# A change to a kernel

A Trainium2 kernel in raw Bass. Each change is traced through the code before it is run; then its result is given, and at the end why.

## The inputs

From the reference program:

~~~python
D_MODEL = 1024
BATCH = 1
SEQ = 512
DEPTH = 2
N_META = 16
NORM_EPS = 1e-6
SSM_D_INNER = 2 * D_MODEL
SSM_HEAD_DIM = 64
SSM_HEADS = SSM_D_INNER // SSM_HEAD_DIM
SSM_GROUPS = 4
SSM_HEADS_PER_GROUP = SSM_HEADS // SSM_GROUPS
SSM_STATE = 128
SSM_CONV = 4
SSM_CHUNK = 256
SSM_CONV_DIM = SSM_D_INNER + 2 * SSM_GROUPS * SSM_STATE
SSM_IN_DIM = SSM_D_INNER + SSM_CONV_DIM + SSM_HEADS
SB_HEAD_DIM = 64
SB_HEADS = D_MODEL // SB_HEAD_DIM
SB_WIDTH = SB_HEADS * SB_HEAD_DIM
SB_Q_BLOCK = 128
D_FF = 256 * ((8 * D_MODEL // 3 + 255) // 256)
FFN_CONV = 3
CHUNK = 64
LEFT_CHUNKS = 8
BAND = LEFT_CHUNKS + 1
ATTN_HEAD_DIM = 64
ATTN_HEADS = D_MODEL // ATTN_HEAD_DIM
MAX_REL = 256
DN_HEAD_DIM = 128
DN_HEADS = D_MODEL // DN_HEAD_DIM
DN_WIDTH = DN_HEADS * DN_HEAD_DIM
CONV_K = 4
D_FF_2 = 4 * D_MODEL
EPS = 1e-6
N_MIXERS = 2
N_ATTN_LAYERS = (DEPTH + 1) // 2
N_DN_LAYERS = DEPTH // 2
_drawn_inputs = setup_inputs
def setup_inputs(seed=0):
    out = dict(first_inputs(seed))
    for name, value in second_inputs(seed + 1).items():
        if name != "x":
            out[name + "_2"] = value
    return out
def setup_inputs(seed=0):
    import zlib
    import numpy as np
    out = dict(_drawn_inputs(seed))
    spreads = {}
    factors = {'kv_norm': 4.79,
     'sb_norm': 8.0,
     'ffn_norm': 2.884,
     'ffn_conv_b': 2.796,
     'attn_norm_2': 8.0,
     'attn_rel_bias_2': 4.111,
     'dn_norm_2': 3.619,
     'dn_head_norm_2': 6.276,
     'mlp_norm_2': 3.118,
     'final_norm_2': 2.872}
    for name, (base, spread) in spreads.items():
        noise = np.random.default_rng([zlib.crc32(name.encode()), seed]).standard_normal(out[name].shape)
        drawn = base * np.exp(spread * noise) if base else spread * noise
        out[name] = jnp.asarray(drawn.astype(out[name].dtype))
    for name, factor in factors.items():
        out[name] = (out[name] * factor).astype(out[name].dtype)
    return out
~~~

## The kernel

This version passes the check below. Parts that the changes do not touch are left out, as marked.

~~~python
from contextlib import ExitStack
import concourse.bass as bass
from concourse import mybir
F32 = mybir.dt.float32
F32R = mybir.dt.float32r
ACT = mybir.ActivationFunctionType
ALU = mybir.AluOpType
AX = mybir.AxisListType.X
P = 128
D = 1024
KT = D // P
META = 16
SEQ = 512
LA = META + SEQ
ROW = 576
# ... lines 16 to 41 left out
N_CONST = 11 * P + LA
# ... lines 43 to 66 left out
LBLK = [(128 * i, min(P, LA - 128 * i), LA - 128 * i) for i in range(5)]
LOFF = [0, 528, 928, 1200, 1344]
LT_IN = SEQ + 4
LPK = 1360
LBANK = [[(0, 0, 0, 256), (1, 0, 256, 272)], [(2, 0, 128, 400)], [(3, 0, 256, 272)],
         [(3, 272, 384, 144)], [(3, 416, 512, 16)]]
SBANK = [[(0, 0, 0, 416), (1, 400, 416, 112)], [(1, 0, 128, 400)], [(2, 0, 256, 272)],
         [(2, 272, 384, 144)], [(2, 416, 512, 16)]]
def build_program(nc, slabs, params, x_in, rel_in, consts_in, out):
    ctx = ExitStack()
    with ctx:
        sems = {}
        def S(name):
            if name not in sems:
                sems[name] = ctx.enter_context(nc.semaphore(name))
            return sems[name]
        cursor = [(nc.sbuf_base + 63) // 64 * 64]
        def place(name, shape, dt=F32, at=None):
            size = 4
            for n in shape[1:]:
                size *= n
            if at is None:
                at = cursor[0]
                cursor[0] += (size + 31) // 32 * 32
            return nc.alloc_sbuf_tensor_at(name, shape, dt, offset=at), at
# ... lines 92 to 99 stand in the diff
        A_SIZE = 2 * KT * ROW * 4
        w_raw, W0 = place("w_raw", [P, RING, D])
        w_low = sb("w_low", RING, D, dt=F32R, at=W0)
        w_high = sb("w_high", RING, D, dt=F32R)
        mh, M0 = padded("mid_hi", KT, F32R)
        ml, M1 = padded("mid_lo", KT, F32R)
        X, X0 = place("mix_x", [P, 16, LA])
        B, B0 = place("mix_b", [P, 5, D])
        z_t, _ = padded("z_t", XT, at=M0)
        bc_t = sb("bc_t", 8, LA, at=B0)
        hg_hi, _ = padded("hg_hi", XT, F32R, M0)
        hg_lo = sb("hg_lo", XT, LA, dt=F32R, at=X0)
        v_tmp, _ = padded("v_tmp", KT, at=M0)
        zd_t, _ = padded("zd_t", KT, at=M1)
        rstd = sb("rstd", LA)
        rvar, RVAR_AT = place("rvar", [P, LA])
        sqa, SQA_AT = place("sqa", [P, LA])
        sqb, SQB_AT = place("sqb", [P, LA])
        eps_col = sb("eps", 1)
        join_gain = sb("join_gain", KT)
        par = sb("par", N_PARAM)
        cst, CST_AT = place("consts", [P, N_CONST])
        ident = cst[:, 0:P]
        neg_ones = cst[:, P:2 * P]
        neg_tri = cst[:, 2 * P:3 * P]
        causal = cst[:, 3 * P:4 * P]
        levels = cst[:, 4 * P:11 * P].rearrange("p (k n) -> p k n", k=7)
        ones = cst[:, 11 * P:N_CONST]
# ... lines 128 to 132 left out
        C_SIZE = nc.sbuf_usable_end - C0
        ps = ctx.enter_context(nc.psum_tensor("ps", [P, 8, 512], F32))
        def scratch(prefix, start, size):
            at = [start]
            def take(name, *shape, dt=F32):
                at[0] = (at[0] + 31) // 32 * 32
                n = 4
                for s in shape:
                    n *= s
                at[0] += n
                assert at[0] <= start + size, (prefix, name, at[0] - start - size)
                return sb(prefix + name, *shape, dt=dt, at=at[0] - n)
            return take
# ... lines 146 to 161 left out
        def slab_hi(act, s, i=0):
            n = s + AHEAD
            act.wait_ge(S(f"w_loaded{n % RING}"), 16 * (n // RING + 1) + 16 * i)
            act.activation(w_high[:, n % RING, :], w_raw[:, n % RING, :], ACT.Copy).then_inc(S("w_hi"), 1)
        def slab_lo(dve, s, i=0):
            n = s + AHEAD
            dve.wait_ge(S("w_hi"), n + 1 + 4 * i)
            dve.tensor_tensor(w_low[:, n % RING, :], w_raw[:, n % RING, :],
                              w_high[:, n % RING, :].bitcast(F32), ALU.subtract).then_inc(S("w_lo"), 1)
# ... lines 171 to 220 left out
        def blocks_pe(pe, s, bank, hi, lo, b0, b1, k0, start, stop, T=LA):
# ... lines 222 to 258 left out
        def conv_taps(dve, name, j, i, width, wcol, conv0, T, skip=0):
            src, acc = pad[:, j % 2, :], cacc[:, j % 2, 0:T]
            off = 4 - width + skip
            dve.wait_ge(S("tile_taken"), taken(name, j, i))
            dve.tensor_scalar(acc, src[:, off:off + T], wcol(0), None, ALU.mult).then_inc(S("conv"), 1)
            for k in range(1, width):
                dve.wait_ge(S("conv"), conv0 + width * j + k + width * 4 * i)
                dve.scalar_tensor_tensor(acc, src[:, off + k:off + k + T], wcol(k), acc,
# ... lines 267 to 271 left out
        def split_hi(act, n, xi, kt, gain, T, gk=0):
            sem, v = after_residual(n, kt)
            act.wait_ge(sem, v)
            act.activation(xh[:, kt, 0:T], hv(kt, T), ACT.Copy, scale=gain_col(gain, gk + kt))\
               .then_inc(S("x_hi"), 1)
        def split_lo(dve, xi, kt, gain, T, gk=0):
            dve.wait_ge(S("x_hi"), KT * xi + kt + 1)
            dve.scalar_tensor_tensor(xl[:, kt, 0:T], hv(kt, T), gain_col(gain, gk + kt),
                                     xh[:, kt, 0:T].bitcast(F32), ALU.mult, ALU.subtract).then_inc(S("x_lo"), 1)
# ... lines 281 to 313 left out
        def residual_act(act, name, T, n=None, split=None, join=False, first=0):
            s0, kgs = SLAB0[name], KGS[name]
            for u in range(KT):
# ... lines 317 to 326 left out
                elif n == 9:
# ... lines 328 to 333 left out
                    act.activation(hv(u, T), hv(u, T), ACT.Copy, scale=col("final_norm_2", u)).then_inc(S("y_gain"), 1)
# ... lines 335 to 349 left out
        def stats_pe(pe, n, T):
# ... lines 351 to 353 left out
            for k, (c, m) in enumerate(halves(T)):
                mm = pe.matmul(ps[:, 4 + k, 0:m], ones[:, 0:P], sqa[:, c:c + m], start=True, stop=n < 9)
            if n == 9:
                pe.wait_ge(S("squares"), 8 * (stat_no(n) + 1))
                mm = pe.matmul(ps[:, 4, 0:T], ones[:, 0:P], square_of(KT - 1)[:, 0:T], start=False, stop=True)
# ... lines 359 to 371 left out
        def ffn_pe(pe, layer, n, xi):
            pair = 0
            T, TD = ffn_tokens(layer)
            for r, k in enumerate(FFN_ROUNDS):
                gemm(pe, f"ffn{layer}_up{r}", xh, xl, T, ready=(S("x_lo"), KT * xi) if r == 0 else None,
# ... lines 377 to 379 left out
        def ffn_dve(dve, layer, n, split):
# ... lines 381 to 384 left out
            for r, k in enumerate(FFN_ROUNDS):
# ... lines 386 to 389 left out
                def hid_lo(q, i):
                    dve.wait_ge(S("mid_hi"), mid0 + q + 1 + 2 * i)
                    dve.tensor_tensor(tile_of(ml, q + 2 * i, TD), t1[:, q, 0:TD], tile_of(mh, q + 2 * i, TD).bitcast(F32),
                                      ALU.subtract).then_inc(S("mid_lo"), 1)
# ... lines 394 to 414 left out
        def ffn_act(act, layer, n, n_next, split):
# ... lines 416 to 419 left out
            for r, k in enumerate(FFN_ROUNDS):
# ... lines 421 to 425 left out
                def body(j, i):
# ... lines 427 to 433 left out
                    else:
                        act.wait_ge(S("hidden"), g0 + q + 1 + 2 * i)
                        act.activation(tile_of(mh, q + 2 * i, TD), t1[:, q, 0:TD], ACT.Copy).then_inc(S("mid_hi"), 1)
# ... lines 437 to 439 left out
        def mlp_pe(pe, layer, n, xi):
            for r in range(MT // KT):
                gemm(pe, f"mlp{layer}_up{r}", xh, xl, SEQ, ready=(S("x_lo"), KT * xi) if r == 0 else None,
                     norm=n if r == 0 else None)
                gemm(pe, f"mlp{layer}_down{r}", mh, ml, SEQ, ready=(S("mid_lo"), MID0[f"mlp{layer}"] + KT * r))
        def mlp_dve(dve, layer, n, split):
            stats_dve(dve, n)
            for r in range(MT // KT):
                name = f"mlp{layer}_up{r}"
                mid0, u0 = MID0[f"mlp{layer}"] + KT * r, 32 * layer + KT * r
                def hid_lo(j, i):
                    dve.wait_ge(S("mid_hi"), mid0 + j + 1 + 4 * i)
                    dve.wait_ge(S("squared"), u0 + j + 1 + 4 * i)
                    dve.tensor_tensor(ml[:, bass.ds(j + 4 * i, 1), 0:SEQ].rearrange("p a t -> p (a t)"),
                                      t2[:, j % 2, 0:SEQ],
                                      mh[:, bass.ds(j + 4 * i, 1), 0:SEQ].rearrange("p a t -> p (a t)").bitcast(F32),
                                      ALU.subtract).then_inc(S("mid_lo"), 1)
# ... lines 457 to 546 left out
        take = scratch("ssd_", PAD_AT, nc.sbuf_usable_end - PAD_AT)
        dec = take("decay", 4, SEQ)
        cbm = take("cb", 2, SEQ)
        gsq1 = take("gsq1", LA)
        take = scratch("ssdc_", C0, C_SIZE)
        a_two = take("a_two", LA, dt=F32R)
        sel_r = take("sel", P, dt=F32R)
        later_r = take("later", P, dt=F32R)
        dt_in = take("dt_in", LA)
        ext = sb("ssdc_ext", SSM_HEADS, META, at=C0 + (LA + 2 * P) * 4)
        take = scratch("ssda_", A0, A_SIZE)
        x_tok = take("x_tok", 2, 5, 512)
        st_t = take("state", 2, 3, 512)
        pick2 = take("pick2", 2, P, dt=F32R)
        take = scratch("ssdb_", B0 + 8 * LA * 4, 5 * D * 4 - 8 * LA * 4)
        a_tok = take("a_tok", 5, SSM_HEADS)
        a_neg = take("a_neg", 4, SSM_HEADS)
        nega = take("nega", 1)
        pick_r = take("pick", SSM_HEADS, dt=F32R)
        w_tok = take("w_tok", 3, SSM_HEADS)
        e_tot = take("e_tot", 2, SSM_HEADS)
        cbx = take("cb_ext", GROUPS, META)
        cbc = take("cb_corner", GROUPS, META)
        into = sb("ssd_into", 2, LA - P, at=CST_AT + 4 * 4 * P)
        corner = sb("ssd_corner", SSM_HEADS, META, at=RVAR_AT)
# ... lines 572 to 579 left out
        CHUNK = ((0, P), (P, P), (2 * P, P), (3 * P, P + META))
# ... lines 581 to 589 left out
        def packed(i, t):
            return LOFF[i] + t - LBLK[i][0]
# ... lines 592 to 607 left out
        def ssd_pe(pe):
            gemm(pe, "dt", xh, xl, LA, ready=(S("x_lo"), 0), norm=0)
# ... lines 610 to 615 left out
            def rows_to_tokens():
                for g in range(GROUPS):
                    pe.matmul(ps[:, 6, 320 + META * g:336 + META * g], bc_t[:, g, 384:SEQ], bc_t[:, GROUPS + g, SEQ:LA],
                              start=True, stop=True)
                for g in range(GROUPS):
                    pe.matmul(ps[0:META, 6, 384 + META * g:400 + META * g], bc_t[:, g, SEQ:LA],
# ... lines 622 to 624 left out
                for i, (s0, n, _) in enumerate(LBLK):
                    pe.transpose(ps[0:n, 7, 32 * i:32 * i + 32], source_rows[:, s0:s0 + n], ident[R32, R32])
                pe.matmul(ps[:, 6, 160:256], ones[R32, 0:P], end_rows.rearrange("p c h -> p (c h)"), start=True, stop=True)
                mm = pe.matmul(ps[:, 5, :], ones[R32, 0:P], last_rows.rearrange("p h t -> p (h t)"), start=True, stop=True)
                mm.then_inc(S("ssd_rows_t"), 1)
            def bcast(hh):
# ... lines 631 to 633 left out
                pe.matmul(ps[:, b0, :], pick, a_two[:, 0:SEQ], start=True, stop=False, skip_group_check=True)
                mm = pe.matmul(ps[:, b0, :].rearrange("p (a t) -> p a t", a=4), sel_r[:],
                               later_r[:].rearrange("p (a t) -> p a t", a=1).to_broadcast((P, 4, P)),
                               start=False, stop=True, skip_group_check=True)
# ... lines 638 to 644 left out
            def prep(g, k):
# ... lines 646 to 648 left out
                if k == CB:
                    for s0, n, _ in LBLK[:4]:
                        mm = pe.matmul(ps[:, b, s0:s0 + P], bc_t[:, g, s0:s0 + P], bc_t[:, GROUPS + g, s0:s0 + P],
                                       start=True, stop=True)
                elif k == BT:
                    for c in range(3):
                        mm = pe.transpose(ps[:, b, P * c:P * c + P], bc_t[:, g, P * c:P * c + P], ident[:])
                elif k < U:
                    s0, n, _ = LBLK[k - X_T]
# ... lines 658 to 664 left out
            def y_pair(p):
# ... lines 666 to 672 left out
                for i in range(4):
                    for po, d, hh in both:
                        pe.matmul(ps[po:po + 64, Y_BANK, P * i:P * i + P], x_tok[:, g % 2, i, d:d + 64],
                                  dec[:, hh % 4, P * i:P * i + P], start=True, stop=True, skip_group_check=True)
                for po, d, hh in both:
                    pe.matmul(ps[po:po + 64, Y_BANK + 1, 0:META], x_tok[:, g % 2, 3, d:d + 64], ext[:, hh, :],
                              start=True, stop=False, skip_group_check=True)
                for po, d, hh in both:
                    pe.matmul(ps[po:po + 64, Y_BANK + 1, 0:META], x_tok[0:META, g % 2, 4, d:d + 64], corner[0:META, hh, :],
                              start=False, stop=True, skip_group_check=True)
                if p % 4 == 0:
                    pe.wait_ge(S("ssd_prep_taken"), PREPS * (g + 1))
                for c in range(3):
                    t0, n = CHUNK[c + 1]
                    mm = pe.matmul(ps[:, Y_BANK + 1, META + t0 - P:META + t0 - P + n], st_t[:, g % 2, c, f:f + P],
                                   bc_t[:, GROUPS + g, t0:t0 + n], start=True, stop=True, skip_group_check=True)
                mm.then_inc(S("ssd_y"), 1)
            def group_sum(g, b0):
                pe.wait_ge(S("ssd_gsq"), 7 * (g + 1))
                for k, (c, m) in enumerate(halves(LA)):
                    mm = pe.matmul(ps[:, b0 + k, 0:m], ones[:, 0:P], gsq[g % 2][:, c:c + m], start=True, stop=True)
# ... lines 694 to 760 left out
        def ssd_act(act):
# ... lines 762 to 778 left out
            def factors():
# ... lines 780 to 782 left out
                v = corner[0:META, :, :]
# ... lines 784 to 792 left out
            def pick_pair(p):
                op = act.activation(pick2[:, p % 2, :].rearrange("p (a n) -> p a n", a=2),
                                    pick_r[:, 2 * p:2 * p + 2].rearrange("p (a o) -> p a o", o=1).to_broadcast((P, 2, 64)),
                                    ACT.Copy)
# ... lines 797 to 813 left out
            def group_hi(g, f):
                t = 4 * g + f
                act.wait_ge(S("hg_full"), t + 1)
                act.activation(hg_hi[:, t, :], X[:, t, :], ACT.Copy).then_inc(S("hg_hi"), 1)
            def take_prep(g, k):
# ... lines 819 to 822 left out
                elif k == BT:
                    dst, src = bc_t[:, g, 0:3 * P], ps[:, b, 0:3 * P]
                elif k < U:
                    n = LBLK[k - X_T][1]
# ... lines 827 to 829 left out
                act.activation(dst, src, ACT.Copy).then_inc(S("ssd_prep_taken"), 1)
# ... lines 831 to 838 left out
            for j in range(XT):
                if j:
                    slab_hi(act, Z0 + j)
                if j == 2:
# ... lines 843 to 845 left out
                    for rows, k in ((R32, 0), (R_LO, SSM_HEADS), (R_NONE, 0)):
                        act.activation(pick_r[rows, :], ident[rows, k:k + SSM_HEADS], ACT.Copy)
                    act.activation(sel_r[:], ident, ACT.Copy).then_inc(S("ssd_split"), 1)
                if j == 7:
                    act.wait_ge(S("ssd_scan"), 1)
                    act.activation(a_two[R2, :], a_rows[R2, :], ACT.Copy)
# ... lines 852 to 904 left out
        def ssd_dve(dve):
# ... lines 906 to 919 left out
            def decay_rows():
# ... lines 921 to 926 left out
                for t0, n in CHUNK:
                    op = dve.tensor_tensor_scan(a_rows[R2, t0:t0 + n], ones[R2, 0:n], row_u[:, t0:t0 + n], 0.0,
                                                ALU.mult, ALU.add)
                op.then_inc(S("ssd_scan"), 1)
                dve.tensor_scalar(a_two[R_NONE, :], ones[R_NONE, 0:1].to_broadcast((P - 2 * SSM_HEADS, LA)), 0.0, None,
                                  ALU.mult)
                dve.tensor_scalar(ln_rows, dt_rows[R32, :], 1e-37, None, ALU.max)
                dve.tensor_scalar(later_r[:], causal, 1.0, BIG, ALU.subtract, ALU.mult).then_inc(S("ssd_split"), 1)
# ... lines 935 to 938 left out
                dve.tensor_tensor(last_rows, head.rearrange("p (h o) -> p h o", o=1).to_broadcast((SSM_HEADS, SSM_HEADS, META)),
                                  a_rows[R32, SEQ:LA].rearrange("p (o t) -> p o t", o=1)
                                  .to_broadcast((SSM_HEADS, SSM_HEADS, META)), ALU.mult).then_inc(S("ssd_scan"), 1)
            def source():
                dve.wait_ge(S("ssd_split"), 3)
                dve.tensor_tensor(source_rows, a_rows[R32, :], ln_rows, ALU.subtract)
                dve.tensor_tensor(a_two[R_LO, :], a_rows[R_LO, :], a_two[R_LO, :].bitcast(F32), ALU.subtract)\
                   .then_inc(S("ssd_split"), 1)
            def tokens():
                dve.wait_ge(S("ssd_rows_t"), 1)
                dve.tensor_copy(a_tok[:, 0:4, :].rearrange("p a b -> p (a b)"), ps[:, 7, 0:128])
                dve.tensor_copy(a_tok[0:META, 4, :], ps[0:META, 7, 128:160]).then_inc(S("ssd_tok"), 1)
                dve.tensor_copy(cbx[:].rearrange("p g t -> p (g t)"), ps[:, 6, 320:384])
                dve.tensor_copy(cbc[0:META, :, :].rearrange("p g t -> p (g t)"), ps[0:META, 6, 384:448])
                dve.tensor_copy(e_tot[:].rearrange("p c h -> p (c h)"), ps[:, 6, 192:256])
                dve.wait_ge(S("ssd_tok"), 1)
                dve.tensor_tensor(w_tok[:].rearrange("p c h -> p (c h)"), ps[:, 6, 160:256],
                                  a_tok[:, 0:3, :].rearrange("p c h -> p (c h)"), ALU.subtract)
                for t, n, i in ((ext, P, 3), (corner, META, 4)):
                    dve.tensor_tensor(t[0:n, :, :], ps[0:n, 5, :].rearrange("p (h t) -> p h t", h=SSM_HEADS),
                                      a_tok[0:n, i, :].rearrange("p (h o) -> p h o", o=1)
                                      .to_broadcast((n, SSM_HEADS, META)), ALU.subtract)
                dve.tensor_scalar(a_neg[:], a_tok[:, 0:4, :], -1.0, None, ALU.mult).then_inc(S("ssd_tok"), 1)
                dve.wait_ge(S("ssd_tok"), 2)
                dve.tensor_tensor(corner[0:META, :, :], corner[0:META, :, :],
                                  later_r[0:META, 0:META].bitcast(F32).rearrange("p (o t) -> p o t", o=1)
                                  .to_broadcast((META, SSM_HEADS, META)), ALU.add).then_inc(S("ssd_tok"), 1)
            def corners():
                dve.wait_ge(S("ssd_split"), 5)
                for t, cb, n in ((ext, cbx, P), (corner, cbc, META)):
                    for g in range(GROUPS):
                        v = t[0:n, HPG * g:HPG * g + HPG, :]
                        dve.tensor_tensor(v, v, cb[0:n, g, :].rearrange("p (o t) -> p o t", o=1)
                                          .to_broadcast((n, HPG, META)), ALU.mult)
# ... lines 973 to 989 left out
            def take_y(p):
# ... lines 991 to 995 left out
                dve.tensor_tensor(into[:, p % 2, :], ps[:, Y_BANK + 1, META:META + LA - P], into[:, p % 2, :], ALU.mult)\
# ... lines 997 to 1010 left out
            def group_lo(g, f):
                t = 4 * g + f
                dve.wait_ge(S("hg_hi"), t + 1)
                dve.tensor_tensor(hg_lo[:, t, :], X[:, t, :], hg_hi[:, t, :].bitcast(F32),
                                  ALU.subtract).then_inc(S("hg_lo"), 1)
# ... lines 1016 to 1071 left out
            for w in range(SSM_HEADS - FIRST_OUT, 4 * KT):
# ... lines 1073 to 1078 left out
                elif w == 19:
# ... lines 1080 to 1083 left out
                elif w == 20:
                    group_lo(last, 2)
                    group_lo(last, 3)
                elif w > 3 * KT:
# ... lines 1088 to 1113 left out
                more = g + 1 < GROUPS
                if more:
                    for c in range(3):
                        weigh(g + 1, c)
                for f in (1, 2, 3):
                    add_square(g, f)
            pool.wait_ge(S("ssd_gsum"), GROUPS)
            stats_pool(pool, 1, LA)
        take = scratch("sb_", PAD_AT, nc.sbuf_usable_end - PAD_AT)
        sp_t = take("softplus", 3, LPK)
# ... lines 1124 to 1137 stand in the diff
        SB_PARTS = [((4, 3, 2), ((4, 2, 416, 512, 16), (3, 2, 272, 384, 144), (2, 2, 0, 256, 272)),
                     ((P, 2, 0, LOFF[2], 416), (META, 2, 416, LOFF[4], 16)),
                     ((P, LOFF[2], LOFF[4]), (META, LOFF[4], LPK))),
                    ((1,), ((1, 1, 0, 128, 400), (0, 1, 400, 416, 112)),
                     ((P, 1, 0, LOFF[1], 400), (P, 1, 400, 416, 112)), ((P, 416, LOFF[2]),)),
                    ((0,), ((0, 0, 0, 0, 416),), ((P, 0, 0, 0, 416),), ((P, 0, 416),))]
        NH = 16
        SV, TV0 = SLAB0["vq"], TILE0["vq"]
        def sb_base(hh):
            return 2 + 3 * (hh % 2)
# ... lines 1148 to 1163 left out
        def sb_pe(pe):
            gemm(pe, "k", xh, xl, LA, ready=(S("x_lo"), 16), norm=2)
            def v_half(f, half, bank):
                s = SV + 2 * f
                if half == 0:
# ... lines 1169 to 1171 left out
                    elif f > 1:
# ... lines 1173 to 1178 left out
            def q_half(f, half, bank):
                s = SV + 2 * f + 1
                if half == 0:
# ... lines 1182 to 1186 left out
                    pe.wait_ge(S("x_lo"), 32)
# ... lines 1188 to 1190 left out
            def v_transposes(f):
                pe.wait_ge(S("tile_taken"), 2 + v_tile(f) + 1)
                for i, (s0, n, _) in enumerate(LBLK):
                    mm = pe.transpose(ps[0:n, vt_bank(f) + i // 4, P * (i % 4):P * (i % 4) + P], X[:, 15, s0:s0 + n], ident[:])
                mm.then_inc(S("sb_vt"), 1)
            def logits(hh):
# ... lines 1197 to 1203 left out
                def block(i, piece, start):
                    s0, n, _ = LBLK[i]
                    bk, c, t, m = SBANK[i][piece]
# ... lines 1207 to 1212 left out
                    return pe.matmul(ps[0:n, b0 + bk, c:c + m], k, q, start=start, stop=True, skip_group_check=True)
                block(3, 0, True)
                block(1, 0, True).then_inc(S("block1"), 1)
                block(4, 0, False).then_inc(S("sb_block4"), 1)
                block(0, 0, True)
                pe.wait_ge(S("sb_block4"), hh + 1)
                block(2, 0, False).then_inc(S("sb_logits"), 1)
                pe.wait_ge(S("block1"), hh + 1)
                block(0, 1, False).then_inc(S("sb_logits"), 1)
            def subtract_sums(hh):
# ... lines 1223 to 1246 stand in the diff
                    pe.wait_ge(S("tile_taken"), 2 + q_tile(p + 2) + 1)
                elif p == 6:
                    pe.wait_ge(S("tile_taken"), 2 + TILE0["sb_out0"] + 3)
                else:
                    pe.wait_ge(S("sb_min"), 3 * 15 + 3)
                for k, (blocks, _, _, _) in enumerate(SB_PARTS):
                    pe.wait_ge(S("sb_w"), 3 * (2 * p + 1) + k + 1)
                    for i in blocks:
                        s0 = LBLK[i][0]
                        for bk, c, l0, m in O_PIECES:
                            t = max(l0, s0)
                            if t < l0 + m:
                                for z in range(2):
                                    hh = 2 * p + z
                                    mm = pe.matmul(ps[64 * z:64 * z + 64, o_bank(p) + bk, c + t - l0:c + m],
                                                   B[:, i, 64 * hh:64 * hh + 64],
                                                   sp_t[:, hh % 3, packed(i, t):packed(i, t) + l0 + m - t],
                                                   start=(bk, i) in ((1, 4), (0, 1)), stop=i == 0, skip_group_check=True)
# ... lines 1265 to 1273 left out
            def out_early(u):
                if u == 0:
                    pe.wait_ge(S("sb_o"), 6)
                elif u == 3:
                    pe.wait_ge(S("sb_o"), 7)
                elif u == 4:
# ... lines 1280 to 1325 left out
        def sb_act(act):
            stats_act(act, 2, LA)
            for j in range(KT):
# ... lines 1329 to 1333 left out
                act.activation(mh[:, j, :], h[:, j, :], ACT.Copy, scale=col("sb_norm", j)).then_inc(S("x_hi"), 1)
# ... lines 1335 to 1337 left out
            def softplus_parts(hh, between=None):
# ... lines 1339 to 1342 left out
                for _, _, spans, _ in SB_PARTS:
                    for n, bk, c, o, m in spans:
                        op = act.activation(log_t[0:n, o:o + m], ps[0:n, b0 + bk, c:c + m], ACT.Abs)
                op.then_inc(S("sb_abs"), 1)
                act.wait_ge(S("sb_abs"), hh + 1)
                act.activation(log_t[:, 0:LOFF[4]], log_t[:, 0:LOFF[4]], ACT.Exp, scale=-1.0)
                act.activation(log_t[0:META, LOFF[4]:LPK], log_t[0:META, LOFF[4]:LPK], ACT.Exp, scale=-1.0)\
# ... lines 1350 to 1357 left out
            def weights(hh):
                w = sp_t[:, hh % 3, :]
                for k, (_, _, _, parts) in enumerate(SB_PARTS):
                    act.wait_ge(S("sb_min"), 3 * hh + k + 1)
                    for n, o, e in parts:
                        op = act.activation(w[0:n, o:e], w[0:n, o:e], ACT.Exp)
                    op.then_inc(S("sb_exp"), 1)
            def softplus_hi(hh):
                if hh:
                    act.wait_ge(S("sb_sums"), 3 * hh)
                for k in range(3):
                    act.wait_ge(S("sb_masked"), 3 * hh + k + 1)
# ... lines 1370 to 1381 stand in the diff
            softplus_hi(0)
            softplus_parts(1)
            for p in range(KT):
                slab_hi(act, SV + 4 + 2 * p)
                softplus_hi(2 * p + 1)
                weights(2 * p)
                if p + 1 < KT:
                    softplus_parts(2 * p + 2)
                weights(2 * p + 1)
                slab_hi(act, SV + 5 + 2 * p)
# ... lines 1392 to 1401 left out
        def sb_dve(dve):
            stats_dve(dve, 2)
            for j in range(KT):
                slab_lo(dve, SLAB0["k"] + j)
                take_scaled(dve, "k", j, 0, X[:, j, :], LA)
                dve.wait_ge(S("x_hi"), KT * 3 + j + 1)
                dve.scalar_tensor_tensor(ml[:, j, :], h[:, j, :], col("sb_norm", j), mh[:, j, :].bitcast(F32),
                                         ALU.mult, ALU.subtract).then_inc(S("x_lo"), 1)
# ... lines 1410 to 1417 left out
            def take_vt(f):
# ... lines 1419 to 1421 left out
                dve.tensor_copy(B[0:META, 4, P * f:P * f + P], ps[0:META, b + 1, 0:P]).then_inc(S("tile_taken"), 1)
            def softplus_sum(hh):
                b0, w, s = sb_base(hh), log_t, sp_t[:, hh % 3, :]
                if hh >= 3:
                    dve.wait_ge(S("sb_values"), (hh - 3) // 2 + 1)
                for k, (_, _, spans, _) in enumerate(SB_PARTS):
                    dve.wait_ge(S("sb_ln"), 3 * hh + k + 1)
                    for n, bk, c, o, m in spans:
                        op = dve.scalar_tensor_tensor(s[0:n, o:o + m], ps[0:n, b0 + bk, c:c + m], 0.0, w[0:n, o:o + m],
                                                      ALU.max, ALU.add)
                    op.then_inc(S("sb_softplus"), 1)
            def log_weights(hh):
                b0, w = sb_base(hh), sp_t[:, hh % 3, :]
                for k, (_, _, spans, _) in enumerate(SB_PARTS):
                    dve.wait_ge(S("sb_sums"), 3 * hh + k + 1)
                    for n, bk, c, o, m in spans:
                        op = dve.tensor_scalar(w[0:n, o:o + m], ps[0:n, b0 + bk, c:c + m], 0.0, None, ALU.min)
                    op.then_inc(S("sb_min"), 1)
            def softplus_lo(hh):
                for k in range(3):
                    dve.wait_ge(S("sb_sp_hi"), 3 * hh + k + 1)
                    if k < 2:
                        dve.wait_ge(S("sb_run"), 3 * hh + 2 + k)
# ... lines 1445 to 1450 stand in the diff
                for bk, c, l0, m in O_PIECES:
                    op = dve.tensor_tensor(o_lo[:, p, l0:l0 + m], ps[:, o_bank(p) + bk, c:c + m],
                                           o_hi[:, p, l0:l0 + m].bitcast(F32), ALU.subtract)
                op.then_inc(S("sb_o"), 1)
            def add_out(r, u, bank):
                s, t = SLAB0[f"sb_out{r}"] + u // 2, TILE0[f"sb_out{r}"] + u
                if u % 2:
                    dve.wait_ge(S("slab_done"), s + 1)
                else:
# ... lines 1460 to 1463 left out
            for rows in (sp_t[:, :, LOFF[4]:LPK], B[:, 4, :]):
# ... lines 1465 to 1509 left out
        def sb_pool(pool):
            def keep_earlier(hh):
                for k, (blocks, _, _, _) in enumerate(SB_PARTS):
                    pool.wait_ge(S("sb_exp"), 3 * hh + k + 1)
                    for i in blocks:
                        n = LBLK[i][1]
                        v = sp_t[0:n, hh % 3, LOFF[i]:LOFF[i] + n]
# ... lines 1517 to 1519 left out
            def running_sums(hh):
                if hh:
                    pool.wait_ge(S("sb_sums"), 3 * hh)
                for k, (blocks, _, _, _) in enumerate(SB_PARTS):
                    pool.wait_ge(S("sb_softplus"), 3 * hh + k + 1)
                    for i in blocks:
                        n, nl = LBLK[i][1:]
                        v = sp_t[0:n, hh % 3, LOFF[i]:LOFF[i] + n]
# ... lines 1528 to 1530 left out
                    for i in blocks:
                        if i in run_t:
                            n, nl = LBLK[i][1:]
                            own, sums = sp_t[:, hh % 3, LOFF[i]:LOFF[i] + nl], run_t[i]
                            earlier = sp_t[:, hh % 3, LOFF[4]:LPK] if i == 3 else run_t[i + 1][:]
                            pool.wait_ge(S("sb_masked"), 3 * hh + k + 1)
                            if i < 3:
                                pool.wait_ge(S("sb_run"), 3 * hh + 3 - i)
                            pool.tensor_copy(sums[:, 0:P], own[:, 0:P])
                            pool.tensor_tensor(sums[:, P:nl], own[:, P:nl], earlier, ALU.add).then_inc(S("sb_run"), 1)
# ... lines 1541 to 1548 left out
        def join_pe(pe):
            pe.wait_ge(S("sumsq"), 7 * 5)
            pe.matmul(ps[:, 4, :], ones[:, 0:P], sqa[:, 0:SEQ], start=True, stop=True)
            pe.wait_ge(S("join_sum"), KT - 1)
            pe.matmul(ps[:, 5, :], ones[:, 0:P], t1[:, 0, 0:SEQ], start=True, stop=True).then_inc(S("stat_ready"), 1)
# ... lines 1554 to 1571 left out
        def join_state(dve, kt):
            dve.wait_ge(S("join_rstd"), 1)
            dve.wait_ge(S("x_lo"), 48)
            dve.scalar_tensor_tensor(hv(kt, SEQ), hv(kt, SEQ), col("final_norm", kt), rvar[:, 0:SEQ],
                                     ALU.mult, ALU.mult).then_inc(S("x2_done"), 1)
        take = scratch("rel_", PAD_AT, nc.sbuf_usable_end - PAD_AT)
        prob = take("prob", 2, 1280)
        probT = take("probT", 2, 1280)
        rmax = take("rmax", 2, 4)
        rsum = take("rsum", 2, 4)
        rel_k = take("k_swap", 3 * P)
        rel_q = sb("rel_q_swap", 2 * P, at=SQA_AT)
        rel_t = sb("rel_bias", 2, SEQ, at=B0 + 4 * D * 4)
        v_row = sb("rel_v", SEQ, at=SQB_AT)
# ... lines 1586 to 1588 left out
        T_AT = [(3, 0), (4, 0), (5, 0), (4, 384)]
# ... lines 1590 to 1604 left out
        def rel_pe(pe):
# ... lines 1606 to 1620 left out
            def scores(hh):
# ... lines 1622 to 1628 left out
                def block(i):
                    n, (bk, c) = P * (i + 1), S_AT[i]
# ... lines 1631 to 1634 left out
                    return pe.matmul(ps[:, bk, c:c + n], q, k, start=True, stop=True, skip_group_check=True)
# ... lines 1636 to 1640 left out
            def transposes(hh):
# ... lines 1642 to 1646 left out
                for j in range(4):
                    bk, c = T_AT[j]
                    for i in range(j, 4):
                        mm = pe.transpose(ps[:, bk, c + P * (i - j):c + P * (i - j + 1)],
                                          prob[:, hh % 2, POFF[i] + P * j:POFF[i] + P * j + P], ident[:])
                mm.then_inc(S("rel_t"), 1)
            def values(p):
# ... lines 1654 to 1659 left out
                for j in range(4):
                    n = SEQ - P * j
                    for z in range(2):
                        hh = 2 * p + z
                        mm = pe.matmul(ps[64 * z:64 * z + 64, O_BANK, P * j:SEQ], B[:, j, 64 * hh:64 * hh + 64],
                                       probT[:, z, TOFF[j]:TOFF[j] + n], start=j == 0, stop=j == 3, skip_group_check=True)
# ... lines 1666 to 1677 left out
            for b in range(KT):
                pe.wait_ge(S("x_lo"), 40 + b + 1)
# ... lines 1680 to 1689 left out
            for hh in range(NH):
                if hh + 1 < NH:
                    scores(hh + 1)
                for k in range(3):
# ... lines 1694 to 1700 left out
                    elif k == 1:
# ... lines 1702 to 1705 left out
                        elif hh % 2:
# ... lines 1707 to 1710 left out
        def rel_act(act):
# ... lines 1712 to 1721 left out
            def take_t(hh):
# ... lines 1723 to 1725 left out
                act.activation(probT[:, hh % 2, 0:512], ps[:, 3, :], ACT.Copy).then_inc(S("rel_ta"), 1)
            def out_hi(p):
                act.wait_ge(S("rel_values"), p + 1)
                act.activation(mh[:, p, 0:SEQ], ps[:, O_BANK, :], ACT.Copy).then_inc(S("rel_o_hi"), 1)
# ... lines 1730 to 1747 left out
        def rel_dve(dve):
            slab_lo(dve, SR)
            join_dve(dve)
            def take_unit(n):
# ... lines 1752 to 1756 left out
                elif kind == 1:
# ... lines 1758 to 1767 left out
            def maxima(hh):
# ... lines 1769 to 1771 left out
                for i in S_ORDER:
                    n, (bk, c) = P * (i + 1), S_AT[i]
# ... lines 1774 to 1777 left out
                    dve.tensor_tensor_reduce(prob[:, hh % 2, POFF[i]:POFF[i] + n], ps[:, bk, c:c + n],
# ... lines 1779 to 1791 left out
            def take_t(hh):
# ... lines 1793 to 1795 left out
                for j in range(1, 4):
                    n, (bk, c) = SEQ - P * j, T_AT[j]
                    op = dve.tensor_copy(probT[:, hh % 2, TOFF[j]:TOFF[j] + n], ps[:, bk, c:c + n])
                op.then_inc(S("rel_tb"), 1)
            def out_lo(p):
                dve.wait_ge(S("rel_o_hi"), p + 1)
                dve.tensor_tensor(ml[:, p, 0:SEQ], ps[:, O_BANK, :], mh[:, p, 0:SEQ].bitcast(F32),
                                  ALU.subtract).then_inc(S("rel_o"), 1)
# ... lines 1804 to 1827 left out
            for hh in range(NH):
# ... lines 1829 to 1844 left out
                elif hh % 2:
# ... lines 1846 to 1864 left out
        take = scratch("dn_", A0, A_SIZE)
        k_tok = take("k_tok", CH, D)
        big = [take(f"big{i}", CH, P) for i in range(8)]
        t1a = [sb(f"dn_t{i}", CH, P, at=at) for i, at in enumerate(
# ... lines 1869 to 1918 left out
        def dn_pe(pe):
            gemm(pe, "ab", xh, xl, SEQ, ready=(S("x_lo"), KT * 7), norm=7)
# ... lines 1921 to 1926 left out
            def after_z(j):
                for u in L2_AFTER.get(j, ()):
# ... lines 1929 to 1931 left out
                    pe.matmul(ps[:, 4 + u % 4, :], ones[:, 0:P], l2_buf[u % NL2], start=True, stop=True).then_inc(S("l2_sum"), 1)
# ... lines 1933 to 1938 left out
                elif j == 5:
# ... lines 1940 to 1947 left out
                elif j == 6:
# ... lines 1949 to 1951 left out
                elif j == 7:
# ... lines 1953 to 1961 left out
            def out_sums(pr):
                for z in range(2):
                    pe.wait_ge(S("dn_osq"), 2 * pr + z + 1)
                    pe.wait_ge(S("dn_kb"), min(2 * pr + 2 + z + 1, DH))
                    pe.matmul(ps[:, 4 * z + 1, :], ones[:, 0:P], osq[z][:, 0:SEQ], start=True, stop=True)\
                      .then_inc(S("dn_osum"), 1)
            for pr in range(DH // 2):
                both = [(z, 2 * pr + z, 4 * z, buf[z]) for z in range(2)]
                for z, hh, b0, w in both:
                    if pr:
                        pe.wait_ge(S("dn_vnew"), 8 * (pr - 1) + 6 + z + 1)
                    elif z:
# ... lines 1974 to 1989 left out
                def dn_turn(bank, c, a):
                    for r in (DN_TOP, DN_LOW):
                        mm = pe.matmul(ps[r, bank, HALF_P * c:HALF_P * c + HALF_P], a[r, c, 0:HALF_P], ident[r, r],
                                       start=True, stop=True, skip_group_check=True)
# ... lines 1994 to 2046 left out
                for c in range(CH):
# ... lines 2048 to 2053 left out
                    for z, hh, b0, w in both:
# ... lines 2055 to 2061 left out
                        pe.matmul(ps[DN_LOW, b0 + 1, 0:P], w[XTM][DN_LOW, c, 0:HALF_P], src[DN_LOW, :],
                                  start=False, stop=True, skip_group_check=True).then_inc(S("dn_vp"), 1)
# ... lines 2064 to 2075 left out
        def dn_act(act):
# ... lines 2077 to 2134 left out
            def out_hi(pr):
                for z in range(2):
                    hh = 2 * pr + z
                    act.wait_ge(S("dn_ofull"), 2 * hh + 2)
                    act.activation(mh[:, hh, 0:SEQ], zd_t[:, hh, 0:SEQ], ACT.Copy).then_inc(S("dn_o_hi"), 1)
            for pr in range(DH // 2):
# ... lines 2141 to 2149 left out
                for z, hh, b0, w in both:
                    act.activation(w[QG][:].rearrange("p a b -> p (a b)"), ps[:, b0, :], ACT.Exp).then_inc(S("dn_egc"), 1)
                    act.activation(glast[z][:], ps[:, b0, P - 1:SEQ:P], ACT.Copy).then_inc(S("dn_glast"), 1)
# ... lines 2153 to 2191 left out
        def dn_dve(dve):
# ... lines 2193 to 2262 left out
            def out_lo(pr):
                for z in range(2):
                    hh = 2 * pr + z
                    dve.wait_ge(S("dn_o_hi"), hh + 1)
                    dve.tensor_tensor(ml[:, hh, 0:SEQ], zd_t[:, hh, 0:SEQ], mh[:, hh, 0:SEQ].bitcast(F32),
                                      ALU.subtract).then_inc(S("dn_o"), 1)
# ... lines 2269 to 2519 left out
def host_arrays(np, a):
# ... lines 2521 to 2525 left out
    def ffn(layer):
        up, down = interleave(np, a["ffn_w_up"][layer]), a["ffn_w_down"][layer]
        at = 0
# ... lines 2529 to 2593 left out
~~~

## The check

Each version is built for the chip and then run in the instruction-level simulator with its race detector on. The run must end, and the outputs must be finite and agree with the reference within bounds. A version can fail by a data race, a semaphore race, a deadlock, NaN or inf, wrong values, a read of memory that it has not written, or a refusal by the build. The simulator fills memory that was never written with NaN and refuses most reads of bytes that still belong to an earlier tile.

## Change 1, to the kernel above

~~~diff
--- before.py
+++ after.py
@@ -92,8 +92,10 @@
         def sb(name, *shape, dt=F32, at=None):
             return place(name, [P, *shape], dt, at)[0]
         h = sb("h", KT, LA)
+        row_ends = {}
         def padded(name, n, dt=F32, at=None):
             t, at = place(name, [P, n, ROW], dt, at)
+            row_ends[name] = t[:, :, LA:ROW]
             return t[:, :, 0:LA], at
         xh, A0 = padded("x_hi", KT, F32R)
         xl, _ = padded("x_lo", KT, F32R)
@@ -1124,14 +1126,21 @@
         log_t = take("log", LPK)
         sp_lo = sb("sb_softplus_lo", 3, LPK, dt=F32R, at=PAD_AT)
         sp_hi0 = sb("sb_softplus_hi0", LBLK[0][2], dt=F32R, at=SQB_AT)
-        sp_hi1 = sb("sb_softplus_hi1", LOFF[4] - LOFF[1], dt=F32R, at=CST_AT + 4 * 4 * P)
+        sp_hi1 = sb("sb_softplus_hi1", LPK - LOFF[1], dt=F32R, at=CST_AT + 4 * 4 * P)
         tri_r = sb("sb_tri", P, dt=F32R, at=SQA_AT + 4 * LBLK[1][2])
-        SP_SPLIT = ((sp_hi1[:, LOFF[2] - LOFF[1]:LOFF[4] - LOFF[1]], LOFF[2], LOFF[4], 0),
+        SP_SPLIT = ((sp_hi1[:, LOFF[2] - LOFF[1]:LPK - LOFF[1]], LOFF[2], LPK, 0),
                     (sp_hi1[:, 0:LOFF[2] - LOFF[1]], LOFF[1], LOFF[2], 1),
                     (sp_hi0[:, 416:LOFF[1]], 416, LOFF[1], 1),
                     (sp_hi0[:, 0:416], 0, 416, 2))
         run_t = {1: sb("sb_run1", LBLK[1][2], at=SQA_AT), 2: sb("sb_run2", LBLK[2][2], at=RVAR_AT),
                  3: sb("sb_run3", LBLK[3][2], at=RVAR_AT + 4 * LBLK[2][2])}
+        run_lo = {1: sb("sb_run_lo1", LBLK[1][2], dt=F32R, at=SQA_AT), 2: sb("sb_run_lo2", LBLK[2][2], dt=F32R, at=RVAR_AT),
+                  3: sb("sb_run_lo3", LBLK[3][2], dt=F32R, at=RVAR_AT + 4 * LBLK[2][2])}
+        run_hi = {1: take("run_hi1", LBLK[1][2], dt=F32R)[:], 2: row_ends["x_hi"][:, :, 0:LBLK[2][2] // KT],
+                  3: row_ends["x_lo"][:, :, 0:LBLK[3][2] // KT]}
+        ones_r = take("ones", P, dt=F32R)
+        def as_rows(i, v):
+            return v if i == 1 else v.rearrange("p (a n) -> p a n", a=KT)
         q_swap = sb("sb_q_swap", LA - P, at=CST_AT + 4 * 12 * P)
         o_hi = sb("o_hi", KT, LA, dt=F32R, at=X0)
         o_lo = sb("o_lo", KT, LA, dt=F32R, at=X0 + KT * LA * 4)
@@ -1223,24 +1232,25 @@
                 b0 = sb_base(hh)
                 for k, (_, pieces, _, _) in enumerate(SB_PARTS):
                     pe.wait_ge(S("sb_masked"), 3 * hh + k + 1)
-                    pe.wait_ge(S("sb_run"), 3 * hh + (2 if k == 0 else 3))
                     pe.wait_ge(S("sb_sp_lo"), 3 * hh + k + 1)
                     for i, bk, c, t, m in pieces:
                         p = packed(i, t)
-                        if i == 4:
-                            mm = pe.matmul(ps[:, b0 + bk, c:c + m], neg_tri, sp_t[:, hh % 3, p:p + m],
+                        high = sp_hi1[:, p - LOFF[1]:p - LOFF[1] + m] if i else sp_hi0[:, p:p + m]
+                        for v in (high, sp_lo[:, hh % 3, p:p + m]):
+                            mm = pe.matmul(ps[:, b0 + bk, c:c + m], tri_r[:], v,
                                            start=False, stop=True, skip_group_check=True)
-                        else:
-                            high = sp_hi1[:, p - LOFF[1]:p - LOFF[1] + m] if i else sp_hi0[:, p:p + m]
-                            for v in (high, sp_lo[:, hh % 3, p:p + m]):
-                                mm = pe.matmul(ps[:, b0 + bk, c:c + m], tri_r[:], v,
-                                               start=False, stop=True, skip_group_check=True)
                         if i < 4:
                             sj = LBLK[i + 1][0]
                             a = max(t, sj)
-                            later = run_t[i + 1][:, a - sj:t + m - sj] if i < 3 else sp_t[:, hh % 3, packed(4, a):LPK]
-                            mm = pe.matmul(ps[:, b0 + bk, c + a - t:c + m], neg_ones, later,
-                                           start=False, stop=True, skip_group_check=True)
+                            acc = ps[:, b0 + bk, c + a - t:c + m]
+                            if i == 3:
+                                later = (sp_hi1[:, LOFF[4] - LOFF[1]:LPK - LOFF[1]], sp_lo[:, hh % 3, LOFF[4]:LPK])
+                            elif i == 0:
+                                later = (run_hi[1][:, a - sj:t + m - sj], run_lo[1][:, a - sj:t + m - sj])
+                            else:
+                                later, acc = (run_hi[i + 1], as_rows(i + 1, run_lo[i + 1][:])), as_rows(i + 1, acc)
+                            for v in later:
+                                mm = pe.matmul(acc, ones_r[:], v, start=False, stop=True, skip_group_check=True)
                     mm.then_inc(S("sb_sums"), 1)
             def values(p):
                 if p < 6:
@@ -1370,12 +1380,16 @@
                     for high, o, e, part in SP_SPLIT:
                         if part == k:
                             op = act.activation(high, sp_t[:, hh % 3, o:e], ACT.Copy)
+                    for i in ((3,), (2, 1), ())[k]:
+                        act.wait_ge(S("sb_run"), 3 * hh + 4 - i)
+                        op = act.activation(run_hi[i], as_rows(i, run_t[i][:]), ACT.Copy)
                     op.then_inc(S("sb_sp_hi"), 1)
             def out_hi(p):
                 act.wait_ge(S("sb_values"), p + 1)
                 for bk, c, l0, m in O_PIECES:
                     op = act.activation(o_hi[:, p, l0:l0 + m], ps[:, o_bank(p) + bk, c:c + m], ACT.Copy)
                 op.then_inc(S("sb_o_hi"), 1)
+            act.activation(ones_r[:], neg_ones, ACT.Copy)
             act.activation(tri_r[:], neg_tri, ACT.Copy).then_inc(S("sb_tri"), 1)
             act.wait_ge(S("sb_zero"), 1)
             softplus_parts(0)
@@ -1445,6 +1459,9 @@
                     for high, o, e, part in SP_SPLIT:
                         if part == k:
                             op = dve.tensor_tensor(sp_lo[:, hh % 3, o:e], sp_t[:, hh % 3, o:e], high.bitcast(F32), ALU.subtract)
+                    for i in ((3,), (2, 1), ())[k]:
+                        op = dve.tensor_tensor(as_rows(i, run_lo[i][:]), as_rows(i, run_t[i][:]), run_hi[i].bitcast(F32),
+                                               ALU.subtract)
                     op.then_inc(S("sb_sp_lo"), 1)
             def out_lo(p):
                 dve.wait_ge(S("sb_o_hi"), p + 1)
~~~

### Trace

1. The diff, in order.
   - `padded` records `row_ends[name]`, columns 528..576 of each row (48 floats).
   - `sp_hi1` grows from 816 to 832 columns, and `SP_SPLIT` part 0 now ends at `LPK` = 1360 instead of 1344.
   - New: `run_lo` (aliases of `run_t` 1, 2, 3), `run_hi` (1 by `take`, 2 and 3 in the row ends of `x_hi` and `x_lo`), `ones_r` and `as_rows`.
   - `subtract_sums` drops its `sb_run` wait, and all its matmuls take F32R high and low halves.
   - `softplus_hi` waits on `sb_run` and fills `run_hi`; ACT fills `ones_r` ahead of `tri_r`.
   - `softplus_lo` writes `run_lo` in place.

2. Shapes. `LOFF` is 0, 528, 928, 1200, 1344, and the block lengths are 528, 400, 272, 144, 16. `run_hi[2]` is 272 // 8 = 34 per row and `run_hi[3]` is 144 // 8 = 18 per row. Both fit in 48. `as_rows` turns 272 into 8 x 34 and 144 into 8 x 18, exactly. Stepping through the row ends stays within a partition, since dim 0 remains the partition.

3. `sp_hi1` starts at const column 512, so it ends at 512 + 832 = 1344. `levels` spans 512..1408 and `ones` starts at 1408. `neg_ones` is at 128..256. The growth touches neither. `q_swap` starts at 1536, clear of it too.

4. Pieces on PE.
   - k = 0, i = 4: p = 1344, high is `sp_hi1[:, 816:832]`, m = 16.
   - k = 0, i = 3: t = 384, m = 144, a = 512. `acc` is columns c+128..c+144, and both `later` halves are 16 wide.
   - k = 0, i = 2: t = 256, m = 272, a = 384. `acc` is 144 wide, seen as 8 x 18 against `run_hi[3]`.
   - k = 1, i = 1: a = 256, `acc` 272 wide as 8 x 34 against `run_hi[2]`.
   - k = 1, i = 0: t = 416, m = 112, slice 288:400 of run 1.
   - k = 2, i = 0: t = 0, m = 416, a = 128, slice 0:288, `acc` 288 wide.
   All counts agree and no piece leaves its bank. The row flattening is the same for `run_t`, `run_lo`, `run_hi` and `acc`, so column order is kept.

5. Can PE run ahead now that its `sb_run` wait is gone? It waits for `sb_sp_lo` at 3hh+k+1. In `softplus_lo` DVE first waits for `sb_sp_hi` 3hh+k+1, and for k < 2 also `sb_run` 3hh+2+k. The increment sits on the last subtraction. Run 3 is complete at k = 0, runs 2 and 1 at k = 1. i = 2 needs run 3 at k = 0, i = 1 needs run 2 at k = 1, and i = 0 needs run 1 at k = 1 and 2. Each half is made by the wait that PE keeps.

6. Does the in-place `run_lo` destroy a sum that Pool still needs? Pool makes run 3 (`sb_run` 3hh+1), then run 2 from run 3 (3hh+2), then run 1 from run 2 (3hh+3). DVE overwrites run 3 after 3hh+2, and runs 2 and 1 after 3hh+3. ACT reads each run before its `sb_sp_hi` increment, which DVE awaits. For hh = 0 the numbers are 1, 2, 3; for hh = 7 they are 22, 23, 24; for hh = 15 they are 46, 47, 48. Closed by `dve.wait_ge(S("sb_run"), 3 * hh + 2 + k)`.

7. ACT waits `3 * hh + 4 - i`: 3hh+1 for i = 3, 3hh+2 for i = 2, 3hh+3 for i = 1. These match the production order. Could this close a cycle? Pool's run 1 needs `sb_masked` 3hh+2 and softplus parts that DVE produces in `softplus_sum`. ACT's k = 2 trip already needs `sb_masked` 3hh+3, which by Pool's loop order follows the run 1 instructions. The new wait at k = 1 therefore adds nothing that the following trip did not require of Pool, provided Pool needs nothing from the ACT copy of k = 1. Pool's printed waits here are `sb_sums` of the earlier head, `sb_softplus`, `sb_masked` and `sb_run`. None of these depends on `sb_sp_hi` of this head.

8. Reuse by the next head. ACT rewrites `run_hi` and `sp_hi1` only after `sb_sums` 3hh, meaning all PE reads of head hh-1. Pool rewrites `run_t` under the same wait. Good for hh = 1 (3) and hh = 15 (45).

9. Block 4 columns now pass through the split with all 128 partitions, while softplus writes only 16 rows. Are rows 16..127 defined? `for rows in (sp_t[:, :, LOFF[4]:LPK], B[:, 4, :])` prepares them over all three slots, and ACT waits for `sb_zero` before any softplus. The earlier `neg_ones` matmul read the same full rows. With zeros there, high is 0 and low is 0 - 0 = 0, so the rows stay zero for `values`. `sp_lo` is at `PAD_AT`, the place of `sp_t`, so the write is in place.

10. Does that new write of rows 16..127 race with `values` of head hh-3 on PE? DVE passed `sb_values` (hh-3)//2+1 in `softplus_sum` before `softplus_lo`. For hh = 3 the value is 1 and for hh = 15 it is 7, each covering the pair that holds hh-3. Pool's read of block 4 for run 3 precedes `sb_run` 3hh+2. Closed.

11. `ones_r` is copied from `neg_ones` immediately before `tri_r`, whose increment is `sb_tri`. The Trainium skill, on PSUM and on the tensor engine, gives ScalarE a strict FIFO queue with updates at instruction completion, so the increment covers `ones_r`. PE's wait on `sb_tri` is in a left-out line, but it must precede the first `tri_r` matmul. `ones_r` is first used at k = 0, i = 3, after a `tri_r` matmul.

12. Space. The `sb_` scratch was 16320 + 5440 = 21760 bytes; it adds 1600 and 512, giving 23872. The `rel_` scratch in the same region already needs 22080, so at most 1792 bytes are not proved. RING, N_PARAM and lines 128 to 132 are left out, so the total cannot be formed. Placing runs 2 and 3 in row ends saves 1664 bytes, and how much the tail holds stays open.

13. What else lives in those bytes? The row ends belong to `x_hi` and `x_lo`, whose accesses in this phase stop at column 528. The `ssda_` use is over before this phase and `dn_` comes later. The tail of the pad region was last used by earlier layers; ACT reaches `ones_r` after `stats_act(act, 2, LA)` and the k loop, which follow the residual those layers fed. Any other tenant during the phase would be in left-out lines.

14. Operand legality. `tri_r`, `ones_r`, `sp_hi0`, `sp_hi1`, `sp_lo`, `run_hi` and `run_lo` are all F32R and each is written under an F32R name by ACT or DVE. DVE reads high through `.bitcast(F32)`. Row widths 34 and 18 are even. The constants -1 and 0 survive the narrower format, and high plus low keeps the sum near fp32. GpSimd touches only SBUF.

15. Weighing. Waits, aliases, widths and zero rows close. The riskiest new access is the in-place `run_lo` over sums shared by Pool and ACT, closed by DVE's `sb_sp_hi` and `sb_run` waits. The remaining doubt is the unformed space total and unseen tenants of the row ends or pad tail. The forecast is a pass.

Verdict before the run: it passes the check (chance of passing: 80 in 100).

### Result

The version read memory that it had not written, or went out of bounds.

~~~text
RuntimeError: Attempt to read data for sbuf tensor sb_softplus_98 (id: 55) accessed memory that's potentially conflicting with
  - sb_softplus_lo_100 (line 91, 
~~~

## Trying a fix

The message, cut after `line 91,`, says a read through `sb_softplus` (`sp_t`) met bytes that still belong to `sb_softplus_lo` (`sp_lo`). The change ends the first `SP_SPLIT` entry at `LPK`, so `softplus_lo` writes columns 1344..1360 on 128 partitions under the name `sp_lo`. `softplus_sum` and `log_weights` rewrite only `META` = 16 rows there through `sp_t`, so rows 16..127 keep the other owner. `values` then reads all 128 rows through `sp_t`, as does Pool's `earlier` three heads later. A repair can leave block 4's zero rows to `sp_t`. Rewriting them per head would add work and ordering; a separate 16-column low half in columns 32..48 of a row end of `x_lo`, beyond the 18 of `run_hi[3]`, needs no space. `run_lo` has no such slip: Pool rewrites each run whole.

~~~diff
--- before.py
+++ after.py
@@ -1129,5 +1129,6 @@
         sp_hi1 = sb("sb_softplus_hi1", LPK - LOFF[1], dt=F32R, at=CST_AT + 4 * 4 * P)
         tri_r = sb("sb_tri", P, dt=F32R, at=SQA_AT + 4 * LBLK[1][2])
-        SP_SPLIT = ((sp_hi1[:, LOFF[2] - LOFF[1]:LPK - LOFF[1]], LOFF[2], LPK, 0),
+        SP_SPLIT = ((sp_hi1[:, LOFF[2] - LOFF[1]:LOFF[4] - LOFF[1]], LOFF[2], LOFF[4], 0),
+                    (sp_hi1[:, LOFF[4] - LOFF[1]:LPK - LOFF[1]], LOFF[4], LPK, 0),
                     (sp_hi1[:, 0:LOFF[2] - LOFF[1]], LOFF[1], LOFF[2], 1),
                     (sp_hi0[:, 416:LOFF[1]], 416, LOFF[1], 1),
@@ -1142,4 +1143,7 @@
         def as_rows(i, v):
             return v if i == 1 else v.rearrange("p (a n) -> p a n", a=KT)
+        lo4 = row_ends["x_lo"][:, 0, 32:32 + META]
+        def sp_low(hh, o, e):
+            return lo4 if o == LOFF[4] else sp_lo[:, hh % 3, o:e]
         q_swap = sb("sb_q_swap", LA - P, at=CST_AT + 4 * 12 * P)
         o_hi = sb("o_hi", KT, LA, dt=F32R, at=X0)
@@ -1237,5 +1241,5 @@
                         p = packed(i, t)
                         high = sp_hi1[:, p - LOFF[1]:p - LOFF[1] + m] if i else sp_hi0[:, p:p + m]
-                        for v in (high, sp_lo[:, hh % 3, p:p + m]):
+                        for v in (high, sp_low(hh, p, p + m)):
                             mm = pe.matmul(ps[:, b0 + bk, c:c + m], tri_r[:], v,
                                            start=False, stop=True, skip_group_check=True)
@@ -1245,5 +1249,5 @@
                             acc = ps[:, b0 + bk, c + a - t:c + m]
                             if i == 3:
-                                later = (sp_hi1[:, LOFF[4] - LOFF[1]:LPK - LOFF[1]], sp_lo[:, hh % 3, LOFF[4]:LPK])
+                                later = (sp_hi1[:, LOFF[4] - LOFF[1]:LPK - LOFF[1]], sp_low(hh, LOFF[4], LPK))
                             elif i == 0:
                                 later = (run_hi[1][:, a - sj:t + m - sj], run_lo[1][:, a - sj:t + m - sj])
@@ -1459,5 +1463,5 @@
                     for high, o, e, part in SP_SPLIT:
                         if part == k:
-                            op = dve.tensor_tensor(sp_lo[:, hh % 3, o:e], sp_t[:, hh % 3, o:e], high.bitcast(F32), ALU.subtract)
+                            op = dve.tensor_tensor(sp_low(hh, o, e), sp_t[:, hh % 3, o:e], high.bitcast(F32), ALU.subtract)
                     for i in ((3,), (2, 1), ())[k]:
                         op = dve.tensor_tensor(as_rows(i, run_lo[i][:]), as_rows(i, run_t[i][:]), run_hi[i].bitcast(F32),
~~~

Block 4 of `sp_t` is now written only through `sp_t`, so `values` and Pool read bytes of one owner. The single `lo4` is rewritten for head hh after `sb_sp_hi`, which ACT raises only past `sb_sums` 3hh, when PE has read the old one. Increments stay one per part and no space is added. Left-out tenants of the row end, or a later fault that the first one hid, remain possible but weigh less. Chance of passing: 83 in 100.

The patched version passed the check.

The run confirms that nothing in the check refuses the patched version, the borrowed columns of the `x_lo` row end included; it was not run on a chip. The patch cures the ownership fault: the write through `sp_lo` over rows 16 to 127 of block 4 is gone. It keeps the whole split of change 1, at the price of one more ACT copy and one more DVE subtraction per head, and adds no wait. No hunk was tested alone.

## Why change 1 failed

The deciding rule is the check's: for most reads, bytes that belong to another tile must be rewritten under the reading name first, whatever value they hold.

The likely first offender is `values(0)`. Head 3 reuses slot 0 only after `sb_values` reaches 1, so its full-row reads of block 4 come later. Blocks 0 to 3 escape because `log_weights` rewrites all their rows through `sp_t`. Before change 1 the split stopped at `LOFF[4]`, so block 4 never passed to `sp_lo`.

If the fill, whose body is left out, writes zeros as the name `sb_zero` suggests, the stale rows hold 0 - 0 = 0, so a chip would likely read the same zeros and only the checker objects (not run).

The trace in hindsight. Step 9 went wrong. It quoted the fill through `sp_t[:, :, LOFF[4]:LPK]`, argued that the rows stay zero "for `values`", and noted that `sp_lo` shares `PAD_AT` so "the write is in place". It judged the value of the bytes and did not ask which name owned them at the next read, although the check refuses most reads of bytes of another tile. Step 10 examined the same rows, again only for a race. Step 15 then counted aliases and zero rows as closed and named `run_lo` the riskiest new access, though the widened alias write of step 9 was still open.

The printed code shows it: `sp_lo[:, hh % 3, o:e]` has all partitions, the span `(META, 2, 416, LOFF[4], 16)` gives `log_weights` 16 rows, and `values` reads `sp_t[:, ...]` with no row limit.

Step 9's comparison with the earlier `neg_ones` matmul was true of the data, but that read met bytes still held under `sp_t`. Steps 12 and 13 left open the space and unseen tenants of the row ends and pad tail. The patched version keeps those placements, adds no bytes, and passes, so neither was the fault.

To carry over. When a change adds or widens a write through an aliased name, compare the rows and columns it takes with those rewritten under the original name before each later read through that original name. Equal values, zeros included, do not satisfy this simulator's ownership check.
